# A change to a kernel

A Trainium2 kernel in raw Bass. Each change is traced through the code before it is run; then its result is given, and at the end why.

## The inputs

From the reference program:

~~~python
D_MODEL = 1024
BATCH = 1
SEQ = 256
DEPTH = 1
D_RNN = D_MODEL
N_RNN_BLOCKS = 8
RNN_BLOCK = D_RNN // N_RNN_BLOCKS
RNN_CONV_W = 4
LRU_C = 8.0
D_CONF = D_MODEL
CONF_CONV_W = 31
N_GROUPS = 4
EXPERTS_PER_GROUP = 8
N_EXPERTS = N_GROUPS * EXPERTS_PER_GROUP
TOP_K_IN_GROUP = 2
D_EXPERT = 256
RMS_EPS = 1e-6
LN_EPS = 1e-5
SPLITS = (D_RNN, 2 * D_RNN, 2 * D_RNN + D_CONF, 2 * D_RNN + 2 * D_CONF,
          2 * D_RNN + 2 * D_CONF + D_MODEL)
D_IN_PROJ = 2 * D_RNN + 2 * D_CONF + 2 * D_MODEL
kernel_name = "hawk_conformer_hmoe_block"
_drawn_inputs = setup_inputs
def setup_inputs(seed: int = 0) -> dict:
    key = jax.random.key(seed)
    ks = jax.random.split(key, 24)
    f32 = jnp.float32
    L = DEPTH
    def nrm(k, shape, scale):
        return jax.random.normal(k, shape, f32) * scale
    a0 = jax.random.uniform(ks[6], (L, D_RNN), f32, 0.9, 0.999)
    return {
        "x": jax.random.normal(ks[0], (BATCH, SEQ, D_MODEL), f32),
        "g_mix": 1.0 + nrm(ks[1], (L, D_MODEL), 0.01),
        "w_in": nrm(ks[2], (L, D_MODEL, D_IN_PROJ), D_MODEL ** -0.5),
        "rnn_conv_w": nrm(ks[3], (L, RNN_CONV_W, D_RNN), RNN_CONV_W ** -0.5),
        "rnn_conv_b": nrm(ks[4], (L, D_RNN), 0.01),
        "lru_w_r": nrm(ks[5], (L, N_RNN_BLOCKS, RNN_BLOCK, RNN_BLOCK), RNN_BLOCK ** -0.5),
        "lru_b_r": nrm(ks[7], (L, N_RNN_BLOCKS, RNN_BLOCK), 0.01),
        "lru_w_i": nrm(ks[8], (L, N_RNN_BLOCKS, RNN_BLOCK, RNN_BLOCK), RNN_BLOCK ** -0.5),
        "lru_b_i": nrm(ks[9], (L, N_RNN_BLOCKS, RNN_BLOCK), 0.01),
        "lru_a_param": jnp.log(a0) - jnp.log1p(-a0),
        "w_rnn_out": nrm(ks[10], (L, D_RNN, D_MODEL), D_RNN ** -0.5),
        "conf_conv_w": nrm(ks[11], (L, CONF_CONV_W, D_CONF), CONF_CONV_W ** -0.5),
        "conf_conv_b": nrm(ks[12], (L, D_CONF), 0.01),
        "conf_ln_g": 1.0 + nrm(ks[13], (L, D_CONF), 0.01),
        "conf_ln_b": nrm(ks[14], (L, D_CONF), 0.01),
        "w_conf_out": nrm(ks[15], (L, D_CONF, D_MODEL), D_CONF ** -0.5),
        "w_out": nrm(ks[16], (L, D_MODEL, D_MODEL), D_MODEL ** -0.5),
        "g_ffn": 1.0 + nrm(ks[17], (L, D_MODEL), 0.01),
        "w_group_router": nrm(ks[18], (L, D_MODEL, N_GROUPS), D_MODEL ** -0.5),
        "b_group_router": nrm(ks[19], (L, N_GROUPS), 0.01),
        "w_expert_router": nrm(ks[20], (L, D_MODEL, N_EXPERTS), D_MODEL ** -0.5),
        "b_expert_router": nrm(ks[21], (L, N_EXPERTS), 0.01),
        "w_gate": nrm(ks[22], (L, N_EXPERTS, D_MODEL, D_EXPERT), D_MODEL ** -0.5),
        "w_up": nrm(ks[23], (L, N_EXPERTS, D_MODEL, D_EXPERT), D_MODEL ** -0.5),
        "w_down": nrm(jax.random.fold_in(key, 99), (L, N_EXPERTS, D_EXPERT, D_MODEL), D_EXPERT ** -0.5),
        "g_final": 1.0 + nrm(jax.random.fold_in(key, 100), (D_MODEL,), 0.01),
    }
def setup_inputs(seed=0):
    import zlib
    import numpy as np
    out = dict(_drawn_inputs(seed))
    spreads = {}
    factors = {'g_mix': 12.03,
     'rnn_conv_b': 8.801,
     'lru_b_r': 36.98,
     'lru_b_i': 29.551,
     'conf_ln_g': 200.0,
     'conf_ln_b': 200.0,
     'b_group_router': 21.568,
     'b_expert_router': 64.0,
     'g_final': 181.31,
     'conf_conv_b': 8.0,
     'g_ffn': 8.0}
    for name, (base, spread) in spreads.items():
        noise = np.random.default_rng([zlib.crc32(name.encode()), seed]).standard_normal(out[name].shape)
        drawn = base * np.exp(spread * noise) if base else spread * noise
        out[name] = __import__('jax').numpy.asarray(drawn.astype(out[name].dtype))
    for name, factor in factors.items():
        out[name] = (out[name] * factor).astype(out[name].dtype)
    return out
~~~

## The kernel

This version passes the check below. Parts that the changes do not touch are left out, as marked.

~~~python
import itertools
from contextlib import ExitStack
import concourse.bass as bass
from concourse import mybir
F32 = mybir.dt.float32
F32R = mybir.dt.float32r
BF16 = mybir.dt.bfloat16
I32 = mybir.dt.int32
ALU = mybir.AluOpType
ACT = mybir.ActivationFunctionType
ENG = mybir.EngineType
AX = mybir.AxisListType.X
P = 128
T = 256
TC = T // P
D = 1024
KC = D // P
CONVW = 31
RNNW = 4
LRU_C = 8.0
RMS_EPS = 1e-6
LN_EPS = 1e-5
NG = 4
NE = 32
PER_GROUP = NE // NG
FE = 256
FC = FE // P
SLOTS = 64
QUAD = 4
PANEL = 2048
PN = PANEL // KC
SEG = D // PN
NMIX = 9 * SEG
UNITS = 6
RING = 10
PAIRS = NE // 2
WIDE_GROUP = (True, False, False, True, False)
GROUPS = len(WIDE_GROUP)
BLOCKS = 2 * GROUPS
GROUP_PLACE = [0, *itertools.accumulate(QUAD if wide else 2 * QUAD for wide in WIDE_GROUP)]
FIXED = 8
RANK_PLACES = [(0, 8), (20, 24), (8, 20), (24, 32)]
NARROW_FIXED = slice(4, 8)
ROUND_COPIES = BLOCKS + 1
LAST_OUT = (TC - 1, 1)
MAX_ROUNDS = T // (SLOTS // 2)
QUAD_UNITS = 6
PAIR_QUADS = 2
ROWS_QUAD = 3
GATE, UP, DOWN_ROWS, DOWN = range(4)
SPANS = 2
FIXED_UNITS = FIXED // QUAD * QUAD_UNITS
SPAN_UNITS = NE // QUAD // SPANS * QUAD_UNITS
def rows_quad(quad):
    return quad % (SPAN_UNITS // QUAD_UNITS) == ROWS_QUAD
def quad_part(n):
    quad, m = divmod(n, QUAD_UNITS)
    if n % SPAN_UNITS < PAIR_QUADS * QUAD_UNITS:
        return quad, (GATE, UP, DOWN)[m % 3], m // 3
    return quad, (GATE, UP, DOWN_ROWS if rows_quad(quad) else DOWN)[m // 2], m % 2
def unit_places(n):
    quad, part, second = quad_part(n)
    if part == DOWN_ROWS:
        return [QUAD * quad + j for j in range(QUAD)]
    return [QUAD * quad + 2 * second + j for j in range(2)]
def landed(n):
    return sum(16 * (4 if quad_part(m)[1] == DOWN_ROWS else 2) for m in range(n % RING, n + 1, RING))
def last_in(slot):
    return slot + (SPAN_UNITS - 1 - slot) // RING * RING
def group_places(u):
    return GROUP_PLACE[u], GROUP_PLACE[u + 1] - GROUP_PLACE[u]
SECOND = 512.0
LOW = 6
K_RNN, K_GELU, K_GA, K_GB, K_YA, K_YB, K_WOUT = (n * SEG for n in range(2, 9))
SPLIT = list(range(1, NMIX))
POOL_LO = list(range(2, K_YB + 1)) + [K_WOUT + 2, K_WOUT + 3]
DVE_LO = [k for k in SPLIT if k not in POOL_LO]
HI_SLOT, MIX_SLOT = SEG, 2 * SEG
GFIN_SLOT = 4
LRU_BANKS = 6
WLO_PARTS = 2
R_GMIX, R_RCB, R_RCW, R_BR, R_BI, R_A, R_CCB, R_LNG, R_LNB, R_GFFN, R_CCW = 0, 1, 2, 6, 7, 8, 9, 10, 11, 12, 13
NROW = R_CCW + CONVW
def bcast(ap, axis, n):
    shape = list(ap.shape)
    shape[axis] = n
    return ap.broadcast_to(shape)
def build(nc, x, g_mix, w_in, rnn_conv_w, rnn_conv_b, lru_w_r, lru_b_r, lru_w_i, lru_b_i, lru_a_param,
# ... lines 89 to 93 left out
    def sb(name, shape, dt=F32, where=None):
        return (where or stack).enter_context(nc.sbuf_tensor(name, shape, dt))
    def loop(engine, lo, hi):
        return nc.Fori(lo, hi, engines=(engine,), hint_back_edge=True)
    def count_register(engine):
        register = nc.alloc_registers("count", engines=(engine,))
        nc.regs_mov(register, 1)
        return register
    def sem(name):
        return stack.enter_context(nc.semaphore(name))
    with stack:
        ps = stack.enter_context(nc.psum_tensor("ps", [P, 8, 512], F32))
# ... lines 106 to 109 left out
            hres = sb("hres", [P, TC, D], F32, alias)
            actT = sb("actT", [P, KC, T], F32, alias)
# ... lines 112 to 115 left out
        par = sb("par", [P, KC, NROW])
        ident = sb("ident", [P, P])
# ... lines 118 to 123 left out
        wrt = sb("wrt", [P, KC, NG + NE])
        brt = sb("brt", [P, NG + NE])
        stat = sb("stat", [P, 22])
# ... lines 127 to 137 left out
        ssp = sb("ssp", [P, TC, SEG])
        u_hi = sb("u_hi", [P, KC, T], F32R, mixer_mem)
        u_lo = sb("u_lo", [P, KC, T], F32R, mixer_mem)
        MIXER = [("bufB", 0), ("bufG", 0), ("cpad", CONVW - 1), ("bufC", 0), ("bufD", 0), ("gateB", 0),
# ... lines 142 to 152 left out
        lnw = sb("lnw", [P, 3, T], F32, mixer_mem)
# ... lines 154 to 160 left out
            gffn = sb("gffn", [P, D], F32, alias)
        hn_hi = sb("hn_hi", [P, TC, D], F32R, moe_mem)
        with ExitStack() as alias:
            hg = sb("hg", [P, TC, D], F32, alias)
# ... lines 165 to 168 left out
            logit = sb("logit", [P, TC, NG + NE], F32, alias)
# ... lines 170 to 182 left out
        router_in = sem("router_in")
        gffn_in = sem("gffn_in")
# ... lines 185 to 203 left out
        act_ssq = sem("act_ssq")
        dve_var = sem("dve_var")
        act_std = sem("act_std")
# ... lines 207 to 211 left out
        dve_split = sem("dve_split")
# ... lines 213 to 237 left out
        dve_h = sem("dve_h")
        pe_hT = sem("pe_hT")
        act_hT = sem("act_hT")
        dve_gw = sem("dve_gw")
        pe_logit = sem("pe_logit")
        dve_rstd2 = sem("dve_rstd2")
        dve_hg = sem("dve_hg")
# ... lines 245 to 287 left out
        def rows_by_chunk(w):
            return w.rearrange("(k p) n -> p k n", p=P)
        win_v = rows_by_chunk(w_in[0])
        tail_v = [rows_by_chunk(w[0]) for w in (w_rnn_out, w_conf_out, w_out)]
        SEG_RNN, SEG_GELU, SEG_CVAL, SEG_CGATE, SEG_GA, SEG_GB = range(6)
        C_CHUNKS = (range(KC // 2), range(KC // 2, KC))
        C_HALVES = (slice(0, KC // 2), slice(KC // 2, KC))
# ... lines 295 to 301 left out
        logit_ps = ps[:, 7, T:T + TC * (NG + NE)].rearrange("p (t e) -> p t e", t=TC)
        group_ps = ps[:, 7, T + TC * (NG + NE):T + TC * (NG + NE) + TC * NG].rearrange("p (t g) -> p t g", t=TC)
        def conv_acc(i, j):
            return ps[:, 6 + i % 2, j * T:(j + 1) * T]
        def lru_bank(m):
            return ps[:, m % LRU_BANKS, 0:T]
        def gate_acc(i, j):
            return ps[:, 4 + i % 2, j * T:(j + 1) * T]
        def rnn_acc(i, j):
            return ps[:, 4 + i % 2, j * T:(j + 1) * T]
        def uT_pair(t, b):
            return t[:, 2 * b:2 * b + 2, :].rearrange("p a b -> p (a b)")
        def by_stride(row):
            return row.rearrange("p (k a) -> p a k", k=KC)
        def unit(n):
            u = n % RING
            if u == RING - 1:
                return extra
            return ring[:, 2 * u:2 * u + 2, :] if u < LOW else ring_high[:, 2 * (u - LOW):2 * (u - LOW) + 2, :]
        def block_experts(b):
            first, n = group_places(b // 2)
            return first + b % 2 * n // 2, n // 2
        def pairs_done(b):
            return block_experts(b)[0] // 2 if b < BLOCKS else PAIRS
        def slot_kn(t, s):
            return t[:, s, :].rearrange("p (k n) -> p k n", k=KC)
# ... lines 328 to 337 left out
        def _(sp):
            for tc in range(TC):
                sp.dma_start(hres[:, tc, :], x_v[:, tc, :]).then_inc(x_in[tc], 16)
            def load_unit(n, quarters=range(4), experts=None):
                _, part, second = quad_part(n)
                experts = experts or unit_places(n)
                dst, full = unit(n), ex_full[n % RING]
                for quarter in quarters:
                    j = quarter // 2
                    if part == DOWN_ROWS:
                        src = w_down[0, bass.ds(experts[quarter], 1), :, :].rearrange("a (f p) n -> p (a f) n", p=P)
                        sp.dma_start(dst[:, j, quarter % 2 * D:(quarter % 2 + 1) * D], src[:, second, :]).then_inc(full, 16)
                    elif quarter % 2 == 0:
                        src = {GATE: w_gate, UP: w_up, DOWN: w_down}[part][0, bass.ds(experts[j], 1), :, :]
                        sp.dma_start(dst[:, j, :], src.rearrange("a (p k) n -> p (a k n)", p=P)).then_inc(full, 16)
            def place_free(span, n):
                if n >= RING:
                    n -= RING
                else:
                    n = last_in(n)
                    span -= 1
                quad, part, second = quad_part(n)
                pair = span * (PAIRS // SPANS) + 2 * quad
                if part < DOWN_ROWS:
                    sp.wait_ge((pe_gu_half, pe_gu)[part], pair + second + 1)
                else:
                    sp.wait_ge(pe_down, pair + (2 if part == DOWN_ROWS else second + 1))
            def placed(at):
                return nc.values_load(order_e[0:1, bass.ds(at, 1)], engines=[ENG.SP], min_val=0, max_val=NE - 1)
            order = [(seg, p) for p in range(SEG) for seg in (SEG_CVAL, SEG_CGATE)]
            order += [(seg, p) for seg in (SEG_RNN, SEG_GELU, SEG_GA, SEG_GB, 6, 7, 8) for p in range(SEG)]
            for k in range(NMIX):
                if k >= SEG:
                    sp.wait_ge(pe_chunk, KC + 2 * (k - SEG + 1))
                seg, p = order[k]
                if seg < 6:
                    src = win_v[:, :, seg * D + p * PN: seg * D + (p + 1) * PN]
                else:
                    src = tail_v[seg - 6][:, :, p * PN:(p + 1) * PN]
                sp.dma_start(slot_kn(ring, MIX_SLOT + k % SEG), src).then_inc(mixw_full[k % SEG], 16)
                if k == 0:
                    for r, v in param_parts:
# ... lines 380 to 383 left out
                if k == K_GB:
                    sp.dma_start(wrt[:, :, 0:NG], rows_by_chunk(w_group_router[0])).then_inc(router_in, 16)
                    sp.dma_start(wrt[:, :, NG:], rows_by_chunk(w_expert_router[0])).then_inc(router_in, 16)
                    sp.dma_start(brt[:, 0:NG], bcast(b_group_router, 0, P)).then_inc(router_in, 16)
                    sp.dma_start(brt[:, NG:], bcast(b_expert_router, 0, P)).then_inc(router_in, 16)
                if K_RNN <= k < K_GA:
                    load_unit((k - K_RNN) // 4, ((k - K_RNN) % 4,))
# ... lines 391 to 397 left out
            sp.wait_ge(dve_yb, 1)
            sp.dma_start(gffn[:, :], bcast(g_ffn, 0, P)).then_inc(gffn_in, 16)
            load_unit(LOW + 2)
            for p in (1, 3):
# ... lines 402 to 433 left out
            def link(ins):
                n[0] += 1
                ins.then_inc(gp_step, 1)
                gp.wait_ge(gp_step, n[0])
# ... lines 438 to 500 left out
        def _(act):
            act.dma_start(gmix, g_mix.rearrange("a (c p) -> (a c) p", p=P)).then_inc(gmix_in, 16)
            def ready(func, n):
                act.activation(stat[:, 16 + n:17 + n], ones[:, 0:1], func)
# ... lines 505 to 516 left out
            def take_conformer(k):
                if k % 2 and k > 3:
                    act.wait_ge(dve_cmul, k // 2 * 2 - 2)
                for j in range(2):
                    c = k // 2 * 2 + j
                    act.wait_ge(pe_chunk, KC + 2 * k + j + 1)
                    d = cpad[:, c, CONVW - 1:] if k % 2 == 0 else gate_acc(k // 2, j)
                    act.activation(d, ps[:, (2 * k + j) % 4, 0:T], ACT.Copy if k % 2 == 0 else ACT.Sigmoid
                                   ).then_inc(act_evac, 1)
            def weight_hi(k):
                act.wait_ge(mixw_full[k % SEG], 16 * (k // SEG + 1))
                act.activation(ring_r[:, HI_SLOT + k % SEG, :], ring[:, MIX_SLOT + k % SEG, :], ACT.Copy
                               ).then_inc(act_whi, 1)
            def take_panel(k, func, dst, chunks=(0, 1)):
                for m in [2 * k + j for j in chunks]:
                    c = m % KC
                    act.wait_ge(pe_chunk, KC + m + 1)
                    act.activation(dst[:, c, 0:T], ps[:, m % 4, 0:T], func).then_inc(act_evac, 1)
            def take_ga(p, chunks=(0, 1)):
                take_panel(K_GA + p, ACT.Sigmoid, gateA, chunks)
            def take_gb(p):
                take_panel(K_GB + p, ACT.Sigmoid, gateB)
            def take_ya(p):
                take_panel(K_YA + p, ACT.Copy, bufD)
            for k in SPLIT[:3]:
                weight_hi(k)
            def first_taps(i):
                act.wait_ge(dve_cmul, i * 2 + 2)
                if i >= 2:
                    act.wait_ge(dve_conv, (i - 1) * 2)
                for c in (2 * i, 2 * i + 1):
                    act.activation(conv_acc(i, c % 2), cpad[:, c, 0:T], ACT.Identity, scale=par[:, c, R_CCW:R_CCW + 1],
                                   bias=par[:, c, R_CCB:R_CCB + 1]).then_inc(act_ctap, 1)
            def take_rnn(i):
                for c in (2 * i, 2 * i + 1):
                    act.wait_ge(pe_chunk, 3 * KC + c + 1)
                    act.activation(bufA[:, c, RNNW - 1:], ps[:, c % 4, 0:T], ACT.Copy).then_inc(act_evac, 1)
            def rnn_first_taps(i):
                act.wait_ge(act_evac, 3 * KC + 2 * i + 2)
                if i < 2:
                    act.wait_ge(dve_cmul, 2 * i + 6)
                else:
                    act.wait_ge(dve_conv4, (i - 1) * 2)
                for c in (2 * i, 2 * i + 1):
                    act.activation(rnn_acc(i, c % 2), bufA[:, c, 0:T], ACT.Identity, scale=par[:, c, R_RCW:R_RCW + 1],
                                   bias=par[:, c, R_RCB:R_RCB + 1]).then_inc(act_tap, 1)
            def lru_exp():
                act.wait_ge(dve_labs, 1)
                act.activation(lru_ps[:, 1, :], lsc[:, 0, :], ACT.Exp, scale=-1.0).then_inc(act_lexp, 1)
                ready(ACT.Sigmoid, 3)
            act.wait_ge(gp_step, 8)
# ... lines 568 to 590 left out
            for m in range(2 * KC):
# ... lines 592 to 594 left out
                act.activation((bufC, bufD)[w][:, c, :], lru_bank(m), ACT.Sigmoid,
                               bias=par[:, c, row:row + 1]).then_inc(act_lru, 1)
            weight_hi(K_GA + 2)
            act.wait_ge(dve_lsc, 1)
# ... lines 599 to 612 left out
            act.wait_ge(act_lru, 4 * KC)
            act.activation(bufB[:, :, :], bufC[:, :, :], ACT.Square).then_inc(act_lru, 1)
            weight_hi(K_GA + 5)
            take_ga(2)
# ... lines 617 to 619 left out
            act.wait_ge(dve_lru, 2)
            act.activation(bufA[:, :, 0:T], bufB[:, :, :], ACT.Sqrt, scale=-1.0).then_inc(act_lru, 1)
            weight_hi(K_GA + 7)
            take_gb(0)
# ... lines 624 to 626 left out
            act.wait_ge(pe_sum, 1)
            act.activation(lnw[:, 0, :], ps[:, 2, 0:T], ACT.Copy, scale=1.0 / D).then_inc(act_mean, 1)
            take_gb(2)
            act.wait_ge(dve_lru, 4)
            act.activation(bufA_r[:, :, 0:T], state.rearrange("p (a b) -> p a b", b=T), ACT.Copy).then_inc(act_split, 1)
            act.wait_ge(dve_cent, 1)
            act.activation(bufB[:, :, :], cpad[:, :, CONVW - 1:], ACT.Square).then_inc(act_sq, 1)
            weight_hi(K_YA + 2)
            take_gb(3)
            weight_hi(K_YA + 3)
            take_ya(0)
            act.wait_ge(pe_sum, 2)
            act.activation(lnw[:, 2, :], ps[:, 5, 0:T], ACT.Sqrt, scale=1.0 / D, bias=stat[:, 20:21]).then_inc(act_sq, 1)
            weight_hi(K_YB)
            take_ya(1)
            act.wait_ge(dve_norm, 1)
            for c in range(KC):
                act.activation(bufC[:, c, :], cpad[:, c, CONVW - 1:], ACT.Silu, scale=par[:, c, R_LNG:R_LNG + 1],
                               bias=par[:, c, R_LNB:R_LNB + 1]).then_inc(act_silu, 1)
            act.wait_ge(act_silu, KC)
            for half in C_HALVES:
                act.activation(cpad_r[:, half, 0:T], bufC[:, half, :], ACT.Copy).then_inc(act_split, 1)
            weight_hi(K_YB + 1)
            take_ya(2)
            take_ya(3)
            for p in range(SEG):
                weight_hi(K_YB + 2 + p)
                for c in (2 * p, 2 * p + 1):
                    act.wait_ge(dve_yb, 2 * c + 2)
                    act.activation(bufA_r[:, c, 0:T], gateA[:, c, :], ACT.Copy).then_inc(act_split, 1)
            weight_hi(K_WOUT + 2)
            weight_hi(K_WOUT + 3)
            def squares(p):
                for tc in range(TC):
                    act.wait_ge(dve_h, 2 * p + tc + 1)
                    n = 2 * p + tc
                    if n >= 3:
                        act.wait_ge(act_ssq, TC + n - 2)
                    act.activation(lnw[:, n % 3, :], hres[:, tc, p * PN:(p + 1) * PN], ACT.Square,
                                   accum_out=ssp[:, tc, p:p + 1]).then_inc(act_ssq, 1)
            def take_hT(p):
                for c in (2 * p, 2 * p + 1):
                    act.wait_ge(pe_hT, c + 1)
                    act.activation(actT[:, c, :], ps[:, c % 2, 0:T], ACT.Copy).then_inc(act_hT, 1)
            ready(ACT.Sqrt, 1)
            for p in range(SEG):
                squares(p)
                if p:
                    take_hT(p - 1)
            act.wait_ge(dve_var, 1)
            act.activation(stat[:, 4:6], stat[:, 2:4], ACT.Sqrt).then_inc(act_std, 1)
            take_hT(SEG - 1)
            act.wait_ge(dve_rstd2, 1)
            act.wait_ge(dve_hg, 2 * SEG)
            for half in range(2):
                cols = slice(half * D // 2, (half + 1) * D // 2)
                for tc in range(TC):
                    act.activation(hg[:, tc, cols], hg[:, tc, cols], ACT.Copy, scale=stat[:, 6 + tc:7 + tc]
                                   ).then_inc(act_scaled, 1)
                for tc in range(TC):
                    act.wait_ge(act_scaled, half * TC + tc + 1)
                    act.activation(hn_hi[:, tc, cols], hg[:, tc, cols], ACT.Copy).then_inc(act_hn, 1)
            act.wait_ge(dve_route, 1)
            act.activation(rt[:, 1, :, 0:NG], rt[:, 0, :, 0:NG], ACT.Exp).then_inc(act_rexp, 1)
            act.wait_ge(dve_route, 2)
            act.activation(stat[:, 2:4], stat[:, 8:10], ACT.Exp).then_inc(act_rexp, 1)
            def weighted_hi(pair, downs, weights):
                act.wait_ge(pe_down, downs)
                act.wait_ge(dve_ws, weights)
                act.activation(y_hi[:, :], ps[:, 6:8, :].rearrange("p a b -> p (a b)"), ACT.Copy,
                               scale=wslot[:, pair:pair + 1]).then_inc(act_yhi, 1)
            count = count_register(ENG.Activation)
            with loop(ENG.Activation, 0, count) as r:
                for u in range(GROUPS):
                    g = r * GROUPS + u
                    for c in range(KC // 2):
                        act.wait_ge(pe_gather, g * (KC // 2) + (c + 1))
                        act.activation(xslot[:, 2 * c:2 * c + 2, :].rearrange("p a b -> p (a b)"), ps[:, 4 + c % 2, :],
                                       ACT.Copy).then_inc(act_xslot, 1)
                    if u:
                        weighted_hi(1, r * PAIRS + pairs_done(2 * u), r * NE + 2 * pairs_done(2 * u))
# ... lines 708 to 719 left out
                for half in range(2):
                    act.wait_ge((pe_down_half, pe_down)[half], (r + 1) * PAIRS)
                    act.activation(y_hi[:, half * 512:(half + 1) * 512], ps[:, 6 + half, :], ACT.Copy,
                                   scale=wslot[:, 1:2]).then_inc(act_yhi, 1)
            n_rounds = nc.snap(count, min_val=1, max_val=MAX_ROUNDS)
            ready(ACT.Sqrt, 2)
            act.wait_ge(pe_scat, n_rounds * (2 * ROUND_COPIES))
            act.activation(xslot[:, 0:4, :].rearrange("p a b -> p (a b)"),
                           ps[:, 0:2, :].rearrange("p a b -> p (a b)"), ACT.Square,
                           accum_out=stat[:, 0:1]).then_inc(act_fssq, 1)
            act.wait_ge(gp_eps, 1)
            act.wait_ge(act_fssq, 1)
            act.activation(stat[:, 4:5], stat[:, 0:1], ACT.Sqrt, scale=1.0 / D, bias=stat[:, 21:22]).then_inc(act_fstd, 1)
            act.wait_ge(dve_fin, 1)
            act.activation(stat[:, 5:6], stat[:, 1:2], ACT.Sqrt, bias=stat[:, 21:22]).then_inc(act_fstd, 1)
            act.wait_ge(dve_fin, 3)
            act.activation(last_cols, ps[:, 3, :], ACT.Copy, scale=stat[:, 7:8]).then_inc(act_last, 1)
        @block.vector
        def _(v):
            n = [0]
            def step(ins):
                n[0] += 1
                ins.then_inc(dve_step, 1)
                return n[0]
            def link(ins):
                v.wait_ge(dve_step, step(ins))
            def weight_lo(k):
                v.wait_ge(act_whi, SPLIT.index(k) + 1)
                v.tensor_tensor(ring_r[:, MIX_SLOT + k % SEG, :], ring[:, MIX_SLOT + k % SEG, :],
                                ring_r[:, HI_SLOT + k % SEG, :].bitcast(F32), ALU.subtract).then_inc(dve_wlo, 1)
            def operand_lo(count, lo, full, hi):
                v.wait_ge(act_split, count - 1)
                v.tensor_tensor(lo, full, hi.bitcast(F32), ALU.subtract).then_inc(dve_split, 1)
            v.wait_ge(pe_gmix, 1)
            v.tensor_copy(lsc[:, 6, :], ps[:, 3, 0:KC]).then_inc(dve_gmix, 1)
            v.wait_ge(act_std, 1)
            v.reciprocal(stat[:, 6:8], stat[:, 4:6]).then_inc(dve_rstd, 1)
            v.wait_ge(dve_rstd, 1)
# ... lines 758 to 762 left out
            v.wait_ge(pe_rstd, 1)
            v.tensor_copy(lnw[:, 0, :], ps[:, 2, 0:T]).then_inc(dve_rstd, 1)
            v.wait_ge(dve_rstd, 2)
            for c in range(KC):
# ... lines 767 to 770 left out
            for b in range(4):
                v.wait_ge(act_evac, 2 * b + 2)
                v.tensor_tensor(uT_pair(u_lo, b), uT_pair(actT, b), uT_pair(u_hi, b).bitcast(F32), ALU.subtract
                                ).then_inc(dve_split, 1)
            weight_lo(SPLIT[0])
            v.wait_ge(pe_par, 1)
# ... lines 777 to 800 left out
            def gated(i):
                v.wait_ge(act_evac, i * 4 + (KC + 4))
                for c in (2 * i, 2 * i + 1):
                    v.tensor_tensor(cpad[:, c, CONVW - 1:], cpad[:, c, CONVW - 1:], gate_acc(i, c % 2), ALU.mult
                                    ).then_inc(dve_cmul, 1)
# ... lines 806 to 818 left out
            def rnn_conv(i):
                v.wait_ge(act_tap, i * 2 + 2)
                for k in range(1, RNNW):
                    for j in range(2):
                        c = 2 * i + j
                        if k > 1:
                            v.wait_ge(dve_rtap, i * 2 * (RNNW - 2) + 2 * (k - 2) + j + 1)
                        v.scalar_tensor_tensor(out=bufB[:, c, :] if k == RNNW - 1 else rnn_acc(i, j),
                                               in0=bufA[:, c, k:k + T], scalar=par[:, c, R_RCW + k:R_RCW + k + 1],
                                               in1=rnn_acc(i, j), op0=ALU.mult, op1=ALU.add
                                               ).then_inc(dve_conv4 if k == RNNW - 1 else dve_rtap, 1)
            def input_gate():
                v.wait_ge(act_lru, 2 * KC)
                v.wait_ge(dve_conv4, KC)
                v.tensor_tensor(bufD[:, :, :], bufD[:, :, :], bufB[:, :, :], ALU.mult).then_inc(dve_lru, 1)
            def chunks(t):
                return t.rearrange("p (a b) -> p a b", b=T)
            def decay_gate():
                v.wait_ge(act_lru, 4 * KC + 1)
                link(v.memset(bufC[:, :, 0:1], 0.0))
                v.scalar_tensor_tensor(out=bufB[:, :, :], in0=bufB[:, :, :], scalar=1.0, in1=bufA[:, :, 0:T],
                                       op0=ALU.add, op1=ALU.mult).then_inc(dve_lru, 1)
# ... lines 841 to 848 left out
            def sum_chunks(src):
                v.tensor_reduce(lnw[:, 1, :], src.rearrange("p c t -> p t c"), AX, ALU.add).then_inc(dve_chunks, 1)
            v.wait_ge(dve_conv, KC)
            sum_chunks(cpad[:, :, CONVW - 1:])
# ... lines 853 to 859 left out
            v.wait_ge(act_mean, 1)
            v.tensor_tensor(centred, centred, bcast(lnw[:, 0:1, :], 1, KC), ALU.subtract).then_inc(dve_cent, 1)
            operand_lo(2, bufG_r[:, :, :], chunks(state), bufA_r[:, :, 0:T])
            v.wait_ge(act_sq, 1)
# ... lines 864 to 866 left out
            link(v.reciprocal(lnw[:, 0, :], lnw[:, 2, :]))
            v.tensor_tensor(centred, centred, bcast(lnw[:, 0:1, :], 1, KC), ALU.mult).then_inc(dve_norm, 1)
            for h, half in enumerate(C_HALVES):
                operand_lo(3 + h, bufC_r[:, half, :], bufC[:, half, :], cpad_r[:, half, 0:T])
            weight_lo(K_GA + 13)
            v.wait_ge(act_evac, 8 * KC)
            link(v.tensor_tensor(gateA[:, :, :], gateA[:, :, :], bufD[:, :, :], ALU.mult))
            for p in range(SEG):
                for c in (2 * p, 2 * p + 1):
                    v.wait_ge(pe_chunk, KC + 7 * KC + c + 1)
                    v.tensor_tensor(gateB[:, c, :], gateB[:, c, :], ps[:, c % 4, 0:T], ALU.mult).then_inc(dve_yb, 1)
                    v.wait_ge(dve_yb, 2 * c + 1)
                    v.tensor_tensor(gateA[:, c, :], gateA[:, c, :], gateB[:, c, :], ALU.add).then_inc(dve_yb, 1)
                for c in (2 * p, 2 * p + 1):
                    operand_lo(5 + c, gateA_r[:, c, :], gateA[:, c, :], bufA_r[:, c, 0:T])
                weight_lo(K_YB + 2 + p)
            def ffn_gain(p):
                for tc in range(TC):
                    v.wait_ge(dve_h, 2 * p + tc + 1)
                    cols = slice(p * PN, (p + 1) * PN)
                    v.tensor_tensor(by_stride(hg[:, tc, :])[:, cols.start // KC:cols.stop // KC, :],
                                    hres[:, tc, cols].rearrange("p (a k) -> p a k", k=KC),
                                    gffn[:, cols].rearrange("p (a k) -> p a k", k=KC), ALU.mult).then_inc(dve_hg, 1)
            for p in range(SEG):
                for tc in range(TC):
                    v.wait_ge(pe_wout, 2 * p + tc + 1)
                    hcol = hres[:, tc, p * PN:(p + 1) * PN]
                    v.tensor_tensor(hcol, hcol, ps[:, 4 + tc, 0:PN], ALU.add).then_inc(dve_h, 1)
                if p == 1:
                    v.wait_ge(gffn_in, 16)
                    v.wait_ge(router_in, 64)
                    for c in range(KC):
                        v.tensor_scalar(wrt[:, c, :], wrt[:, c, :], par[:, c, R_GFFN:R_GFFN + 1], None, ALU.mult
                                        ).then_inc(dve_gw, 1)
                if p >= 1:
                    ffn_gain(p - 1)
            ffn_gain(SEG - 1)
            v.wait_ge(act_ssq, TC + 2 * SEG)
            link(v.tensor_reduce(stat[:, 0:2], ssp[:, :, :], AX, ALU.add))
            v.tensor_scalar(stat[:, 2:4], stat[:, 0:2], 1.0 / D, RMS_EPS, ALU.mult, ALU.add).then_inc(dve_var, 1)
            v.wait_ge(act_std, 2)
            v.reciprocal(stat[:, 6:8], stat[:, 4:6]).then_inc(dve_rstd2, 1)
            v.wait_ge(dve_rstd2, 1)
            def col(k):
                return stat[:, k:k + TC].rearrange("p (t a) -> p t a", a=1)
            v.wait_ge(pe_logit, 1)
            for tc in range(TC):
                last = step(v.scalar_tensor_tensor(out=logit_ps[:, tc, :], in0=ps[:, 2 + tc, 0:NG + NE],
                                                   scalar=stat[:, 6 + tc:7 + tc], in1=brt[:, :],
                                                   op0=ALU.mult, op1=ALU.add))
            v.wait_ge(dve_step, last)
            gl = logit_ps[:, :, 0:NG]
            el = logit_ps[:, :, NG:]
            def grouped(t):
                return t.rearrange("p t (g e) -> p t g e", g=NG)
            def per_group(t):
                return bcast(t.rearrange("p t (g a) -> p t g a", a=1), 3, PER_GROUP)
# ... lines 924 to 933 left out
            v.wait_ge(dve_step, g)
            v.tensor_tensor(rt[:, 0, :, 0:NG], gl, bcast(col(12), 2, NG), ALU.subtract).then_inc(dve_route, 1)
            for tc in range(TC):
                g = step(v.scalar_tensor_tensor(out=q_g[:, tc, :], in0=gl[:, tc, :], scalar=stat[:, 12 + tc:13 + tc],
# ... lines 938 to 980 left out
            def fill_sel(u, ranks):
                first, n = group_places(u)
                for tc in range(TC):
                    ins = v.tensor_tensor(
                        sel[:, tc, :].rearrange("p (e s) -> p e s", e=n),
                        bcast(ranks[:, tc, first:first + n].rearrange("p (e a) -> p e a", a=1), 2, 2 * P // n),
                        bcast(iota_s[:, 0:2 * P // n].rearrange("p (a s) -> p a s", a=1), 1, n), ALU.is_equal)
                return ins
# ... lines 989 to 1000 left out
            link(v.tensor_scalar(place_c[:, 2:3], place_c[:, 1:2], place_k[:, 1:2], place_k[:, 2:3], ALU.mult, ALU.add))
            v.tensor_scalar(place[:, 2, :], place_d[:, :], place_c[:, 2:3], None, ALU.is_equal).then_inc(dve_place, 1)
            over = rt[:, 6:10, :, :].rearrange("p a t e -> p (a t) e")[:, 0:MAX_ROUNDS - 1, :]
            wide_over = T // SLOTS - 1
# ... lines 1005 to 1046 left out
            def weighted_lo(pair, yhis):
                v.wait_ge(act_yhi, yhis)
                v.scalar_tensor_tensor(out=y_lo[:, :], in0=ps[:, 6:8, :].rearrange("p a b -> p (a b)"),
                                       scalar=wslot[:, pair:pair + 1], in1=y_hi[:, :].bitcast(F32),
                                       op0=ALU.mult, op1=ALU.subtract).then_inc(dve_ylo, 1)
# ... lines 1052 to 1105 left out
            def normed(tc, half):
                cols = slice(half * 512, (half + 1) * 512)
                v.scalar_tensor_tensor(out=hres[:, tc, cols], in0=ps[:, 2 * tc + half, :],
                                       scalar=stat[:, 6 + tc:7 + tc], in1=gfin[:, cols],
                                       op0=ALU.mult, op1=ALU.mult).then_inc(dve_out, 1)
# ... lines 1111 to 1119 left out
        def _(pe):
            def keep_warm(n, bank=5):
                for _ in range(n):
                    pe.matmul(ps[:, bank, 0:P], ones[:, :], ones[:, :], start=True, stop=True)
# ... lines 1124 to 1142 left out
            def parameter_columns():
                pe.wait_ge(vec_in, 16 * len(param_parts))
                pe.wait_ge(dve_uT, KC)
                for c in range(KC):
                    last = pe.transpose(ps[:, 7, c * NROW:(c + 1) * NROW], vecs[:, c * P:(c + 1) * P],
                                        ident[0:NROW, 0:NROW])
                last.then_inc(pe_par, 1)
            def whole_panel(s, p, first=False):
                pe.wait_ge(mixw_full[p], s * 16 + 16)
                w = slot_kn(ring, MIX_SLOT + p)
                for m in (2 * p, 2 * p + 1):
                    if not first:
                        pe.wait_ge(act_evac, s * KC + max(KC + m - 3, KC))
                    for k in range(KC):
                        if first and m == 0:
                            pe.wait_ge(dve_uT, k + 1)
                        last = pe.matmul(ps[:, m % 4, 0:T], w[:, k, (m % 2) * P:(m % 2 + 1) * P],
                                         actT[:, k, :], start=(k == 0), stop=(k == KC - 1))
                    last.then_inc(pe_chunk, KC + 1 if first and m == 0 else 1)
            def split_products(dst, w_hi, w_lo, x_hi, x_lo, before=None):
                for k in range(KC):
                    if before:
                        before(k)
                    pe.matmul(dst, w_hi(k), x_hi(k), start=(k == 0), stop=False)
                    pe.matmul(dst, w_hi(k), x_lo(k), start=False, stop=False)
                    last = pe.matmul(dst, w_lo(k), x_hi(k), start=False, stop=(k == KC - 1))
                return last
            def wait_low(k):
                if k in POOL_LO:
                    pe.wait_ge(gp_wlo, WLO_PARTS * (POOL_LO.index(k) + 1))
                else:
                    pe.wait_ge(dve_wlo, DVE_LO.index(k) + 1)
            def wait_low_half(k, c):
                if k not in POOL_LO:
                    if c == 0:
                        pe.wait_ge(dve_wlo, DVE_LO.index(k) + 1)
                elif c % (KC // WLO_PARTS) == 0:
                    pe.wait_ge(gp_wlo, WLO_PARTS * POOL_LO.index(k) + c // (KC // WLO_PARTS) + 1)
            def split_panel(k, x_hi, x_lo, before):
                w_hi, w_lo = slot_kn(ring_r, HI_SLOT + k % SEG), slot_kn(ring_r, MIX_SLOT + k % SEG)
                for m in (2 * k, 2 * k + 1):
                    before(m)
                    cols = slice((m % 2) * P, (m % 2 + 1) * P)
                    split_products(ps[:, m % 4, 0:T], lambda c: w_hi[:, c, cols], lambda c: w_lo[:, c, cols],
                                   lambda c: x_hi[:, c, 0:T], lambda c: x_lo[:, c, 0:T],
                                   before=(lambda c: wait_low_half(k, c)) if m == 2 * k else None).then_inc(pe_chunk, 1)
            def evac_bank(m):
                pe.wait_ge(act_evac, KC + max(m - 3, 0))
# ... lines 1191 to 1207 left out
            def channel_sums(count, bank):
                pe.wait_ge(dve_chunks, count)
                pe.matmul(ps[:, bank, 0:T], ones[:, :], lnw[:, 1, :], start=True, stop=True).then_inc(pe_sum, 1)
            def ga_bank(m):
                if m < 2 * K_GA + 4:
                    pe.wait_ge(act_lru, 2 * KC - 3 + m - 2 * K_GA)
                else:
                    evac_bank(m)
                if m == 2 * (K_GB + 2) + 1:
                    evac_bank(m + 1)
                    channel_sums(1, 2)
                if m == 2 * (K_GB + 3):
                    pe.wait_ge(act_mean, 1)
            for k in range(K_GA, K_YA):
                split_panel(k, u_hi, u_lo, ga_bank)
            pe.wait_ge(dve_split, 4 + 1)
            for k in range(K_YA, K_YB):
                split_panel(k, bufA_r, bufG_r, evac_bank)
                if k == K_YA:
                    channel_sums(2, 5)
            pe.wait_ge(dve_split, 4 + 3)
            def yb_bank(m):
                m -= 2 * K_YB
                if m < 4:
                    pe.wait_ge(act_evac, 8 * KC + m - 3)
                else:
                    pe.wait_ge(dve_yb, 2 * (m - 3) - 1)
            for k in range(K_YB, K_WOUT):
                split_panel(k, cpad_r, bufC_r, yb_bank)
            def h_transposes(p):
                for c in (2 * p, 2 * p + 1):
                    if c >= 2:
                        pe.wait_ge(act_hT, c - 1)
                    for tc in range(TC):
                        pe.wait_ge(dve_h, 2 * p + tc + 1)
                        last = pe.transpose(ps[:, c % 2, tc * P:(tc + 1) * P], hres[:, tc, c * P:(c + 1) * P],
                                            ident[:, :])
                    last.then_inc(pe_hT, 1)
            def logits(p):
                for c in (2 * p, 2 * p + 1):
                    pe.wait_ge(act_hT, c + 1)
                    for tc in range(TC):
                        last = pe.matmul(ps[:, 2 + tc, 0:NG + NE], actT[:, c, tc * P:(tc + 1) * P], wrt[:, c, :],
                                         start=(c == 0), stop=(c == KC - 1))
                return last
            for p in range(SEG):
                wait_low(K_WOUT + p)
                w_hi, w_lo = slot_kn(ring_r, HI_SLOT + p), slot_kn(ring_r, MIX_SLOT + p)
                for tc in range(TC):
                    if p:
                        pe.wait_ge(dve_h, 2 * (p - 1) + tc + 1)
                    tok = slice(tc * P, (tc + 1) * P)
                    split_products(ps[:, 4 + tc, 0:PN], lambda k: bufA_r[:, k, tok], lambda k: gateA_r[:, k, tok],
                                   lambda k: w_hi[:, k, :], lambda k: w_lo[:, k, :],
                                   before=(lambda k: pe.wait_ge(dve_split, 4 + 3 + k + 1)) if p == tc == 0 else None
                                   ).then_inc(pe_wout, 1)
                if p >= 1:
                    h_transposes(p - 1)
                if p == 2:
                    pe.wait_ge(dve_gw, KC)
                if p >= 2:
                    logits(p - 2)
            h_transposes(SEG - 1)
            logits(SEG - 2)
            logits(SEG - 1).then_inc(pe_logit, 1)
            pe.wait_ge(gp_step, 16)
            pe.wait_ge(gp_place, 1)
            for b in range(4):
                if b == 0:
                    pe.wait_ge(act_hT, KC)
                if b == 2:
                    pe.wait_ge(dve_route, 1)
                last = pe.matmul(ps[:, b, :], ident[:, :], hres[:, b // 2, b % 2 * 512:(b % 2 + 1) * 512],
                                 start=True, stop=False, skip_group_check=True)
            last.then_inc(pe_h_in, 1)
            keep_warm(1)
            pe.wait_ge(dve_mask, TC)
# ... lines 1285 to 1296 left out
            def place_ranks():
                pe.wait_ge(dve_place, 1)
                pe.wait_ge(dve_rankT0, 1)
                pe.matmul(order_ps, place_k[:, 0:1], place[:, 2, :], start=True, stop=True)
                for tc in range(TC):
                    pe.matmul(ranks_ps[:, tc * NE:(tc + 1) * NE], rankT0[:, tc * P:(tc + 1) * P],
                              place[:, 2, :], start=True, stop=True)
                pe.matmul(rankT_ps, place[:, 2, :], rankT0[:, :], start=True, stop=True).then_inc(pe_place, 1)
            def scatter(pair, y, halves=(0, 1), stop=False):
                for nn in halves:
                    for tc in range(TC):
                        last = pe.matmul(ps[:, 2 * tc + nn, :], selT[:, pair, tc * P:(tc + 1) * P],
                                         y[:, nn * 512:(nn + 1) * 512], start=False, stop=stop,
                                         skip_group_check=True)
                last.then_inc(pe_scat, 1)
# ... lines 1312 to 1314 left out
                def block_unit(b, part, second):
                    n = block_experts(b)[0] // QUAD * QUAD_UNITS
                    n += [quad_part(n + m)[1:] for m in range(QUAD_UNITS)].index((part, second))
                    span, n = i * SPANS + n // SPAN_UNITS, n % SPAN_UNITS
                    pe.wait_ge(ex_full[n % RING], span * landed(last_in(n % RING)) + landed(n))
                    return unit(n)
# ... lines 1321 to 1413 left out
_INS = ["x", "g_mix", "w_in", "rnn_conv_w", "rnn_conv_b", "lru_w_r", "lru_b_r", "lru_w_i", "lru_b_i",
# ... lines 1415 to 1417 left out
def kernel(**inputs):
# ... lines 1419 to 1423 left out
    for name in _INS:
        a = np.ascontiguousarray(inputs[name])
        arrays[f"in_{name}"] = a
        args.append(nc.dram_tensor(f"in_{name}", a.shape, mybir.dt.from_np(a.dtype), kind="ExternalInput").ap())
    shape = inputs["x"].shape
    out = nc.dram_tensor("out", shape, F32, kind="ExternalOutput").ap()
# ... lines 1430 to 1433 left out
~~~

## The check

Each version is built for the chip and then run in the instruction-level simulator with its race detector on. The run must end, and the outputs must be finite and agree with the reference within bounds. A version can fail by a data race, a semaphore race, a deadlock, NaN or inf, wrong values, a read of memory that it has not written, or a refusal by the build. The simulator fills memory that was never written with NaN and refuses most reads of bytes that still belong to an earlier tile. The race detector takes semaphore waits and drains, with what follows from them, as order. Queue order serves between TensorE's matmuls and transposes, except in the row-tile case below; on another engine it does not order a compute instruction's write after an earlier compute instruction's read, whatever the distance. It also counts as data races, when nothing orders them, two engines on one PSUM bank and 32-partition quadrant, reads included; two matmuls from different row tiles of one tiling mode into one bank and quadrant; and two Pool instructions in which different Q7 cores both read or both write the same 16 partitions, the cores being counted from each operand's start partition. A wait on an engine's compute instruction covers its earlier compute instructions. Most reads of SBUF or PSUM bytes last written under another tensor's name are refused, padding included.

## Change 1, to the kernel above

~~~diff
--- before.py
+++ after.py
@@ -311,6 +311,11 @@
             return ps[:, 4 + i % 2, j * T:(j + 1) * T]
         def uT_pair(t, b):
             return t[:, 2 * b:2 * b + 2, :].rearrange("p a b -> p (a b)")
+        LAST = SEG - 1
+        def hT_ps(c):
+            return ps[:, (0, 1, 6, 7)[c % 4], 0:T]
+        def last_hT(tc):
+            return ps[:, 6 + tc, 0:2 * P].rearrange("p (c t) -> p c t", c=2)
         def by_stride(row):
             return row.rearrange("p (k a) -> p a k", k=KC)
         def unit(n):
@@ -656,26 +661,29 @@
                     act.activation(bufA_r[:, c, 0:T], gateA[:, c, :], ACT.Copy).then_inc(act_split, 1)
             weight_hi(K_WOUT + 2)
             weight_hi(K_WOUT + 3)
-            def squares(p):
-                for tc in range(TC):
-                    act.wait_ge(dve_h, 2 * p + tc + 1)
-                    n = 2 * p + tc
-                    if n >= 3:
-                        act.wait_ge(act_ssq, TC + n - 2)
-                    act.activation(lnw[:, n % 3, :], hres[:, tc, p * PN:(p + 1) * PN], ACT.Square,
-                                   accum_out=ssp[:, tc, p:p + 1]).then_inc(act_ssq, 1)
+            def squares(p, tc):
+                act.wait_ge(dve_h, 2 * p + tc + 1)
+                n = 2 * p + tc
+                if n >= 3:
+                    act.wait_ge(act_ssq, TC + n - 2)
+                act.activation(lnw[:, n % 3, :], hres[:, tc, p * PN:(p + 1) * PN], ACT.Square,
+                               accum_out=ssp[:, tc, p:p + 1]).then_inc(act_ssq, 1)
             def take_hT(p):
                 for c in (2 * p, 2 * p + 1):
                     act.wait_ge(pe_hT, c + 1)
-                    act.activation(actT[:, c, :], ps[:, c % 2, 0:T], ACT.Copy).then_inc(act_hT, 1)
+                    act.activation(actT[:, c, :], hT_ps(c), ACT.Copy).then_inc(act_hT, 1)
             ready(ACT.Sqrt, 1)
             for p in range(SEG):
-                squares(p)
                 if p:
                     take_hT(p - 1)
+                for tc in range(TC):
+                    squares(p, tc)
+                    if p == LAST:
+                        act.wait_ge(pe_hT, 2 * LAST + tc + 1)
+                        act.activation(actT[:, 2 * LAST:, tc * P:(tc + 1) * P], last_hT(tc), ACT.Copy
+                                       ).then_inc(act_hT, 1)
             act.wait_ge(dve_var, 1)
-            act.activation(stat[:, 4:6], stat[:, 2:4], ACT.Sqrt).then_inc(act_std, 1)
-            take_hT(SEG - 1)
+            act.activation(stat[:, 4:6], stat[:, 0:2], ACT.Sqrt, scale=1.0 / D, bias=stat[:, 21:22]).then_inc(act_std, 1)
             act.wait_ge(dve_rstd2, 1)
             act.wait_ge(dve_hg, 2 * SEG)
             for half in range(2):
@@ -880,30 +888,30 @@
                 for c in (2 * p, 2 * p + 1):
                     operand_lo(5 + c, gateA_r[:, c, :], gateA[:, c, :], bufA_r[:, c, 0:T])
                 weight_lo(K_YB + 2 + p)
-            def ffn_gain(p):
-                for tc in range(TC):
-                    v.wait_ge(dve_h, 2 * p + tc + 1)
-                    cols = slice(p * PN, (p + 1) * PN)
-                    v.tensor_tensor(by_stride(hg[:, tc, :])[:, cols.start // KC:cols.stop // KC, :],
-                                    hres[:, tc, cols].rearrange("p (a k) -> p a k", k=KC),
-                                    gffn[:, cols].rearrange("p (a k) -> p a k", k=KC), ALU.mult).then_inc(dve_hg, 1)
+            def ffn_gain(p, tc):
+                cols = slice(p * PN, (p + 1) * PN)
+                v.wait_ge(dve_h, 2 * p + tc + 1)
+                v.tensor_tensor(by_stride(hg[:, tc, :])[:, cols.start // KC:cols.stop // KC, :],
+                                hres[:, tc, cols].rearrange("p (a k) -> p a k", k=KC),
+                                gffn[:, cols].rearrange("p (a k) -> p a k", k=KC), ALU.mult).then_inc(dve_hg, 1)
             for p in range(SEG):
                 for tc in range(TC):
                     v.wait_ge(pe_wout, 2 * p + tc + 1)
                     hcol = hres[:, tc, p * PN:(p + 1) * PN]
                     v.tensor_tensor(hcol, hcol, ps[:, 4 + tc, 0:PN], ALU.add).then_inc(dve_h, 1)
-                if p == 1:
-                    v.wait_ge(gffn_in, 16)
-                    v.wait_ge(router_in, 64)
-                    for c in range(KC):
-                        v.tensor_scalar(wrt[:, c, :], wrt[:, c, :], par[:, c, R_GFFN:R_GFFN + 1], None, ALU.mult
-                                        ).then_inc(dve_gw, 1)
-                if p >= 1:
-                    ffn_gain(p - 1)
-            ffn_gain(SEG - 1)
+                    if p == tc == 0:
+                        v.wait_ge(router_in, 64)
+                        for c in range(KC):
+                            v.tensor_scalar(wrt[:, c, :], wrt[:, c, :], par[:, c, R_GFFN:R_GFFN + 1], None, ALU.mult
+                                            ).then_inc(dve_gw, 1)
+                    if p == 1 and tc == 0:
+                        v.wait_ge(gffn_in, 16)
+                    if p >= 1:
+                        ffn_gain(p - 1, tc)
+                    if p == LAST:
+                        ffn_gain(p, tc)
             v.wait_ge(act_ssq, TC + 2 * SEG)
-            link(v.tensor_reduce(stat[:, 0:2], ssp[:, :, :], AX, ALU.add))
-            v.tensor_scalar(stat[:, 2:4], stat[:, 0:2], 1.0 / D, RMS_EPS, ALU.mult, ALU.add).then_inc(dve_var, 1)
+            v.tensor_reduce(stat[:, 0:2], ssp[:, :, :], AX, ALU.add).then_inc(dve_var, 1)
             v.wait_ge(act_std, 2)
             v.reciprocal(stat[:, 6:8], stat[:, 4:6]).then_inc(dve_rstd2, 1)
             v.wait_ge(dve_rstd2, 1)
@@ -1236,20 +1244,27 @@
                 split_panel(k, cpad_r, bufC_r, yb_bank)
             def h_transposes(p):
                 for c in (2 * p, 2 * p + 1):
-                    if c >= 2:
-                        pe.wait_ge(act_hT, c - 1)
+                    if c >= 4:
+                        pe.wait_ge(act_hT, c - 3)
                     for tc in range(TC):
                         pe.wait_ge(dve_h, 2 * p + tc + 1)
-                        last = pe.transpose(ps[:, c % 2, tc * P:(tc + 1) * P], hres[:, tc, c * P:(c + 1) * P],
+                        last = pe.transpose(hT_ps(c)[:, tc * P:(tc + 1) * P], hres[:, tc, c * P:(c + 1) * P],
                                             ident[:, :])
                     last.then_inc(pe_hT, 1)
-            def logits(p):
-                for c in (2 * p, 2 * p + 1):
-                    pe.wait_ge(act_hT, c + 1)
-                    for tc in range(TC):
-                        last = pe.matmul(ps[:, 2 + tc, 0:NG + NE], actT[:, c, tc * P:(tc + 1) * P], wrt[:, c, :],
-                                         start=(c == 0), stop=(c == KC - 1))
-                return last
+            def last_transposes(tc):
+                pe.wait_ge(act_hT, 4)
+                pe.wait_ge(dve_h, 2 * LAST + tc + 1)
+                for j in range(2):
+                    c = 2 * LAST + j
+                    last = pe.transpose(last_hT(tc)[:, j, :], hres[:, tc, c * P:(c + 1) * P], ident[:, :])
+                last.then_inc(pe_hT, 1)
+            def logit(c, tc):
+                return pe.matmul(ps[:, 2 + tc, 0:NG + NE], actT[:, c, tc * P:(tc + 1) * P], wrt[:, c, :],
+                                 start=(c == 0), stop=(c == KC - 1))
+            def logits(c):
+                pe.wait_ge(act_hT, c + 1)
+                for tc in range(TC):
+                    logit(c, tc)
             for p in range(SEG):
                 wait_low(K_WOUT + p)
                 w_hi, w_lo = slot_kn(ring_r, HI_SLOT + p), slot_kn(ring_r, MIX_SLOT + p)
@@ -1257,19 +1272,29 @@
                     if p:
                         pe.wait_ge(dve_h, 2 * (p - 1) + tc + 1)
                     tok = slice(tc * P, (tc + 1) * P)
+                    def before(k):
+                        if p == tc == 0:
+                            pe.wait_ge(dve_split, 4 + 3 + k + 1)
+                        if p == LAST and tc == 1 and k == 2:
+                            last_transposes(0)
                     split_products(ps[:, 4 + tc, 0:PN], lambda k: bufA_r[:, k, tok], lambda k: gateA_r[:, k, tok],
-                                   lambda k: w_hi[:, k, :], lambda k: w_lo[:, k, :],
-                                   before=(lambda k: pe.wait_ge(dve_split, 4 + 3 + k + 1)) if p == tc == 0 else None
+                                   lambda k: w_hi[:, k, :], lambda k: w_lo[:, k, :], before=before
                                    ).then_inc(pe_wout, 1)
-                if p >= 1:
-                    h_transposes(p - 1)
-                if p == 2:
+                    if p and tc == 0:
+                        h_transposes(p - 1)
+                if p == 1:
                     pe.wait_ge(dve_gw, KC)
-                if p >= 2:
-                    logits(p - 2)
-            h_transposes(SEG - 1)
-            logits(SEG - 2)
-            logits(SEG - 1).then_inc(pe_logit, 1)
+                if 1 <= p < LAST:
+                    logits(2 * p - 2)
+                    logits(2 * p - 1)
+            logits(2 * LAST - 2)
+            last_transposes(1)
+            logits(2 * LAST - 1)
+            for tc in range(TC):
+                pe.wait_ge(act_hT, 2 * LAST + tc + 1)
+                for c in (2 * LAST, 2 * LAST + 1):
+                    last = logit(c, tc)
+            last.then_inc(pe_logit, 1)
             pe.wait_ge(gp_step, 16)
             pe.wait_ge(gp_place, 1)
             for b in range(4):
~~~

### Trace

1. Hunks in diff order.
- Helpers: `LAST` = 3. `hT_ps(c)` uses banks 0, 1, 6, 7. `last_hT(tc)` is bank 6+tc, columns 0:256, viewed as 2x128.
- ACT: `squares` becomes per tile, `take_hT(p-1)` moves before the squares, the last two chunks are copied per token half, and the `act_std` sqrt now reads `stat[:, 0:2]` with bias `stat[:, 21:22]`.
- DVE: `ffn_gain` becomes per tile. The `wrt` scaling moves to p=0, tc=0, and the `gffn_in` wait to p=1, tc=0. One `link` and the write of `stat[:, 2:4]` go away.
- PE helpers: `h_transposes` waits `act_hT` at c-3 from c=4. `last_transposes(tc)`, `logit(c, tc)` and `logits(c)` are new.
- PE loop: `h_transposes(p-1)` follows tc=0, `last_transposes(0)` sits inside the p=3, tc=1 group, logits start at p=1, and the tail is new.

2. Bank reuse of `hT_ps`. Chunks 0..5 go to banks 0, 1, 6, 7, 0, 1. Chunk 4 rewrites bank 0 after `pe.wait_ge(act_hT, c - 3)` = 1, which is ACT's copy of chunk 0. Chunk 5 waits for 2, which is chunk 1. Banks 6 and 7 are then rewritten by `last_hT(0)` and `last_hT(1)` after `pe.wait_ge(act_hT, 4)`, the copies of chunks 2 and 3. Every reuse has its reader retired.

3. What held these banks before? Banks 0 to 3 held the K_YB panels, read by DVE with `dve_yb`. The first transpose needs `dve_h` 1, and DVE issues that after all `dve_yb` work, so the wait covers those reads. Banks 6 and 7 held `conv_acc`, which the DVE convolution is done with before `sum_chunks` by `v.wait_ge(dve_conv, KC)`, and later `state`, which ACT copies (`act_split` 1) and DVE last reads in `operand_lo(2, ...)`. These too lie before `dve_h` 1. The exact placement of `lru_ps` is unprinted, but its ACT write and the LRU gates following it precede `dve_lru` steps, long before `dve_h`.

4. Semaphore `pe_hT`. `h_transposes(0)` in p=1 gives 1, 2; p=2 gives 3, 4; p=3, tc=0 gives 5, 6. `last_transposes(0)` in p=3, tc=1, k=2 gives 7, and `last_transposes(1)` gives 8. ACT waits c+1 for chunks 0..5 and then `2 * LAST + tc + 1` = 7 and 8. The counts agree, and so does the order.

5. Semaphore `act_hT`. ACT adds 1..6 for chunks 0..5, 7 for token half 0 of chunks 6 and 7, and 8 for half 1. PE waits 1, 2 at p=1; 3, 4 at p=2; 5, 6 in the tail; then 7 before tc=0 of chunks 6 and 7, and 8 before tc=1. Count 7 covers both chunks for tokens 0:128, exactly what `logit(6, 0)` and `logit(7, 0)` read. The later `pe.wait_ge(act_hT, KC)` = 8 still holds for the identity matmuls into banks 0 to 3.

6. Can the engines block each other? At p=1 PE finishes group (1,0), which gives `pe_wout` 3, then waits `dve_h` 1 and 2. DVE reaches these after `pe_wout` 1 and 2 and the `wrt` scaling, whose `router_in` loads SP issues at K_GB. ACT then takes chunks 0 and 1 before `squares(1, *)`, and PE goes on to (1,1). `dve_gw` 8 is already underway from p=0.
At p=3 PE does (3,0), then chunks 4 and 5 needing `dve_h` 5, 6 and `act_hT` 1, 2. It enters (3,1) and at k=2 waits `dve_h` 7. DVE needs `pe_wout` 7 for that, the already finished (3,0) group. ACT's order is chunks 4, 5, square (3,0), half 0, square (3,1), half 1; the square (3,1) needs `dve_h` 8, hence `pe_wout` 8, and PE does not wait on that square before it gives `pe_wout` 8. No cycle appears in the printed lines. The `gffn_in` wait depends on SP, whose printed gate is `sp.wait_ge(dve_yb, 1)`; earlier SP lines are partly left out.

7. Does the transpose in the middle of a split group damage the sum? The open group is in bank 5 and the transposes write bank 6. The Trainium skill's PSUM page limits the clearing of written bits to the output's own 2 KiB bank, so bank 5 keeps accumulating. Logits in banks 2 and 3 start at c=0 and stop at c=7, with nothing else writing those banks in between.

8. PSUM conflicts between engines. While DVE reads bank 4 for (3,0), PE writes bank 5 and then bank 6. While ACT reads bank 6 for half 0, PE writes banks 5, 7, 2, 3. Half 1's transposes go to bank 7 after `dve_h` 8. DVE writes `logit_ps` in bank 7 only after `pe_logit`, which follows `act_hT` 8, so ACT's read of bank 7 is finished. `keep_warm` uses bank 5, whose DVE read is closed by the same `dve_h` 8.

9. Shapes. `actT[:, 6:, tc*P:(tc+1)*P]` is [128, 2, 128], as is `last_hT(tc)`. Each transpose output `[:, j, :]` is [128, 128]. Moving `wrt` scaling reads `par` and `wrt`, both written earlier, and PE's first logit comes after `dve_gw` = 8.

10. `hg` is written earlier now. Gain (0,0) runs after `pe_wout` 3 instead of 4, and gains for p=3, tc=0 before `pe_wout` 8. Does `hg` cover something PE still reads? `by_stride` spreads every p over the whole row, and the old code already wrote gains at p=1 while PE read `bufA_r` and `gateA_r` through p=3. An overlap with those long-lived operands would already race. `dve_hg` still totals 8, matching `act.wait_ge(dve_hg, 2 * SEG)`, and each gain waits for its own `dve_h`. Allocation lines are partly left out.

11. The statistics. `tensor_reduce` writes `stat[:, 0:2]` and carries `dve_var`; ACT waits for it. sqrt(sum/D + eps) equals the old formula if column 21 holds RMS_EPS. The old two-step chain through `stat[:, 2:4]` has no other printed reader before ACT's `act_rexp` write. The removed `link` lowers later `dve_step` values, but DVE takes them from the counter `n[0]`; no printed line of another engine waits on `dve_step`.

12. Who writes `stat[:, 21:22]` before this read? The final norm has `act.wait_ge(gp_eps, 1)` in front of its use; the new read has no such wait beside it. The Pool write is left out. Two orderings can serve. The first norm counts `act_std` 1 with no printed DVE variance step (`dve_var` 1 is the second norm's), so its epsilon was most likely added as an ACT bias, which points to column 21 being ready at the start. Independently, ACT has waited on `pe_hT` 7, and PE before that passed `wait_low(K_WOUT + 3)`, a `gp_wlo` wait that covers every earlier Pool instruction. A constant written anywhere before Pool's last weight split is therefore ordered. Only a later write would race, and the printed lines do not show one.

13. The name `logit`. The PE function now has a local function of that name, hiding the SBUF tensor `logit` throughout it. No printed PE line uses the tensor; the remaining PE lines are partly left out.

14. Weighing. Banks, counts, ordering and waits close for the transposes, logits and gains. The riskiest new access is the read of `stat[:, 21:22]` without a nearby `gp_eps` wait; it is closed by PE's `wait_low(K_WOUT + 3)` carried through `pe_hT`, provided the constant is written early. The forecast is a pass; a late Pool write would instead show as a data race or as a read of memory that it has not written.

Verdict before the run: it passes the check (chance of passing: 77 in 100).

### Result

The version passed the check. It also gave the right result on a Trainium2 chip.

## Why change 1 passed

A near version failed with a data race:

~~~text
PsumBankConflict: PSUM bank conflict (core 0): PE WRITE(ps) and the earlier Activation READ(ps) both use PSUM bank 6, partitions 0-31, and nothing orders them: the earlier instruction is Activation instruction #189 and engine PE is only synchronized with Activation instructions through #186.
Prior Instruction I-2160 : ACT Activation wait:S[pe_hT]>=7 out=[dt.float32@actT_set+1536:[[2048, 128], [256, 2], [1, 128]]] in=[dt.float32@ps_set+3072:[[4096, 128], [512, 2], [1, 128]], 0, 1, 0] func=ActivationFunctionType.Copy  update:S[act_hT]++1
[cut]
~~~

From that version to this one:

~~~diff
--- before.py
+++ after.py
@@ -315,6 +315,6 @@
         def hT_ps(c):
             return ps[:, (0, 1, 6, 7)[c % 4], 0:T]
-        def last_hT(t, tc):
-            return t[:, :, tc * P:(tc + 1) * P]
+        def last_hT(tc):
+            return ps[:, 6 + tc, 0:2 * P].rearrange("p (c t) -> p c t", c=2)
         def by_stride(row):
             return row.rearrange("p (k a) -> p a k", k=KC)
@@ -681,5 +681,5 @@
                     if p == LAST:
                         act.wait_ge(pe_hT, 2 * LAST + tc + 1)
-                        act.activation(last_hT(actT[:, 2 * LAST:, :], tc), last_hT(ps[:, 6:8, 0:T], tc), ACT.Copy
+                        act.activation(actT[:, 2 * LAST:, tc * P:(tc + 1) * P], last_hT(tc), ACT.Copy
                                        ).then_inc(act_hT, 1)
             act.wait_ge(dve_var, 1)
@@ -1255,6 +1255,7 @@
                 pe.wait_ge(act_hT, 4)
                 pe.wait_ge(dve_h, 2 * LAST + tc + 1)
-                for c in (2 * LAST, 2 * LAST + 1):
-                    last = pe.transpose(hT_ps(c)[:, tc * P:(tc + 1) * P], hres[:, tc, c * P:(c + 1) * P], ident[:, :])
+                for j in range(2):
+                    c = 2 * LAST + j
+                    last = pe.transpose(last_hT(tc)[:, j, :], hres[:, tc, c * P:(c + 1) * P], ident[:, :])
                 last.then_inc(pe_hT, 1)
             def logit(c, tc):
~~~

The tightest place is the split of the last two chunks by token tile. ACT copies the first tile after `act.wait_ge(pe_hT, 2 * LAST + tc + 1)`, value 7. PE may then issue `last_transposes(1)` with only `act_hT` 5 (from `logits(2 * LAST - 2)`) and `dve_h` 8 behind it. Neither covers the copy that raises `act_hT` to 7.

The line that keeps this right is `return ps[:, 6 + tc, 0:2 * P]...`. Tile 0 of both chunks lies in bank 6 and tile 1 in bank 7, so the unordered read and write never share a bank.

The near version laid banks out by chunk. Its copy read `ps[:, 6:8, 0:T]` and its transposes wrote `hT_ps(c)`, bank 6 for chunk 6. The message shows that copy, `wait:S[pe_hT]>=7`, stepping over two banks. The PE write is not printed in full; it is likely the tile 1 transpose of chunk 6. PE knew Activation only through #186, while the copy was #189. Counting back over chunk 5 and one square, #186 is likely the chunk 4 copy, which matches `act_hT` 5.

The deciding rule comes from the check and the message: two engines on one PSUM bank and 32-partition quadrant need an order, even at disjoint columns. The Trainium skill's PSUM page reports the same as a hardware collision.

The trace in hindsight. The forecast was right. Step 8 decided it: ACT reads bank 6 for half 0 while PE's tile 1 transposes go to bank 7. It did not say that nothing orders the two, and step 14 named the `stat[:, 21:22]` read as riskiest instead.

Step 8 has one false clause: "While DVE reads bank 4 for (3,0), PE writes bank 5 and then bank 6". PE first writes banks 0 and 1 for chunks 4 and 5, and the bank 6 transposes wait for `dve_h` 7, which that DVE instruction raises, so its read is over.

Step 12 guessed when Pool writes column 21; steps 3, 6, 10 and 13 leaned on left-out lines. The pass settles those doubts for the check. The chip gave the right result.

To carry over. When a PSUM read and the writes that feed it are split into finer pieces, list for each piece which banks the reader touches and which the next write touches before any wait covers that read; disjoint columns of one bank are not enough.
